# Two-layer network with differential and top-k sparse attention and product-key experts

A Trainium2 kernel in raw Bass, and a series of changes to it. Each change is traced through the code, then its result is given.

The kernel carries two tiles of 128 tokens through two layers, as four runs with a "mix" stage (attention, first normalization, expert choice) and a "close" stage (residual, gate, second normalization). In each of 32 quads per run, GPSIMD gathers four expert rows per partition into an eight-slot ring `rows`, VectorE forms dot products with `hx`, ScalarE applies Gelu and builds the diagonal matrices `dg`, and TensorE accumulates the weighted rows in `acc`. Between the quads, VectorE, ScalarE and TensorE take parts of other stages from `PLAN`, so that the attention of one run overlaps the expert loop of another. Weights stream on the sync queue through the eight-slot ring `wring`, and the other matmul outputs rotate through six PSUM banks. Everything is ordered by counted semaphores, among them one pair per bank, one per gathered row slot and one per hand-over between engines.

## The inputs

The reference program's inputs, by name, type and shape:

~~~text
x: float32 [1, 256, 1024]
p: float32 [2, 1, 256, 256]
ln_in_g: float32 [1024]
ln_in_b: float32 [1024]
w_in: float32 [2, 1024, 3396]
w_out: float32 [2, 1024, 1024]
diff_lambda: float32 [2, 4, 64]
diff_subln_g: float32 [2, 128]
ln1_g: float32 [2, 1024]
ln1_b: float32 [2, 1024]
peer_wq: float32 [2, 1024, 2048]
peer_subkeys: float32 [2, 8, 2, 128, 128]
peer_u: float32 [2, 16384, 1024]
peer_v: float32 [2, 16384, 1024]
ple_wg: float32 [2, 1024, 1024]
ple_bg: float32 [2, 1024]
ple_wp: float32 [2, 256, 1024]
ln2_g: float32 [2, 1024]
ln2_b: float32 [2, 1024]
~~~

## The kernel

This version passes the check below. Parts that the changes do not touch are left out, as marked.

~~~python
from contextlib import ExitStack
import numpy as np
import concourse.bass as bass
from concourse import mybir
F32 = mybir.dt.float32
U32 = mybir.dt.uint32
ALU = mybir.AluOpType
ACT = mybir.ActivationFunctionType
AX = mybir.AxisListType
D = 1024
T = 128
SEQ = 256
TILES = SEQ // T
DEPTH = 2
KC = D // 128
CHUNK = 64
DH = 64
DIFF_HEADS, DSA_HEADS, IDX_HEADS = 4, 8, 4
DV = 128
TOPK = 64
PH = 8
NKEYS = 128
PK = 16
HALVES = 2 * PH
SLOTS = PH * PK
NEXP = NKEYS * NKEYS
PLE = 256
EPS = 1e-5
ALPHA = (2 * DEPTH) ** 0.25
SCALE = DH ** -0.5
FAR = 3.0e33
TAKEN = -3.0e38
LAM_INIT = [0.8 - 0.6 * float(np.exp(-0.3 * i)) for i in range(DEPTH)]
OWIN = 3396
RUNS = DEPTH * TILES
def slopes(n):
    return [2.0 ** (-8.0 * (i + 1) / n) for i in range(n)]
WRING = 8
U_SQ, U_IQ, U_IW, U_V, U_WO, U_WQ = 8, 16, 19, 20, 28, 36
U_SK = U_WQ + HALVES
MIX_UNITS = U_SK + 2
CLOSE_UNITS = 8 + 2
BANKS = 6
BLOCKS = 4
BT = T // BLOCKS
QUADS = SLOTS // 4
RING = 8
GROUPS = 4
GQ = QUADS // GROUPS
GS = SLOTS // GROUPS
P_IN, P_LN1, P_LN2, P_BG, P_PAR, PROWS = 0, 2, 6, 10, 12, 16
S_PAR, S_G, S_B, S_BG = range(4)
class Run:
    def __init__(self, stage, n):
        self.stage, self.n, self.layer, self.tile = stage, n, n // TILES, n % TILES
        self.keys = T * (self.tile + 1)
        self.key = (stage, n)
MIX = [Run("mix", n) for n in range(RUNS)]
CLOSE = [Run("close", n) for n in range(RUNS)]
def score_banks(run, name, heads):
    per = 512 // run.keys
    return [f"{name}{i}" for i in range(2 * (heads // 2 // per))]
# ... lines 63 to 93 left out
MIX_PLAN = [
# ... lines 95 to 111 left out
CLOSE_PLAN = [
# ... lines 113 to 115 left out
START_PE = ("T par idx dq0 dq1 dk0 dk1 ds sq0 sq1 sk0 sk1 dv0 dv1 ss dpt sv0 dpv sv1 spt spv gb mT mix0a mix0b mix1a mix1b "
            "h1T pq0a pq0b ps0 pq1a pq1b ps1 pq2a pq2b perm0").split()
START_ACT = ("embed0 embed1 rows T par idx dq1 dk1 ds exps sq1 sk1 dv1 dpt dpv sexp sv1 spt rms gb mT norm1 move h1T pq0b ps0 "
             "pq1b ps1 pq2b C0").split()
START_DVE = "embed0 embed1 ds wts sel0 sel1 far ss rms rms2 merge norm1 A0 B0 C0 perm0 A1".split()
FIRST_PLAN = [
# ... lines 122 to 125 left out
CLOSE_SHIFT = 6
FIRST_SHIFT = 5
def make_plan():
# ... lines 129 to 131 left out
    plan["DVE"][0] = [(0, p, MIX[0]) for p in START_DVE]
    def lay(phase, rows, run, shift):
        for part, *quads in rows:
            for e, q in zip(("PE", "ACT", "DVE"), quads):
                if q is not None:
                    q += shift
                    plan[e][phase + q // QUADS].append((q % QUADS, part, run))
# ... lines 139 to 152 left out
PLAN = make_plan()
def pe_order():
    for phase in range(RUNS + 2):
        if 1 <= phase <= RUNS:
            if phase == 1:
                yield "hx0", MIX[0]
            yield "hx1", MIX[phase - 1]
        for q, part, run in PLAN["PE"][phase]:
            yield part, run
        if 1 <= phase < RUNS:
            yield "hx0", MIX[phase]
def count_uses():
    bank, unit, b, u = {}, {}, 0, 0
    for part, run in pe_order():
        for name in banks_of(run, part):
            bank[run.key, name] = (b % BANKS, b // BANKS)
            b += 1
        for k in units_of(part):
            unit[run.key, k] = (u % WRING, u // WRING)
            u += 1
    return bank, unit
BANK, UNIT = count_uses()
class Count:
    def __init__(self, sem):
        self.sem, self.n = sem, 0
    def one(self):
        self.n += 1
        return 1
def build(nc, t):
# ... lines 182 to 184 left out
    with ctx:
        def sb(name, shape, dt=F32):
            return ctx.enter_context(nc.sbuf_tensor(name, shape, dt))
        def sem(name):
            return ctx.enter_context(nc.semaphore(name))
# ... lines 190 to 225 left out
        g_of = sb("g_of", [128, 2, SLOTS])
        dots, gel = sb("dots", [128, RING]), sb("gel", [128, RING])
        acc = ctx.enter_context(nc.psum_tensor("acc", [128, D], F32))
        banks = [ctx.enter_context(nc.psum_tensor(f"bank{i}", [128, 512], F32)) for i in range(BANKS)]
# ... lines 230 to 235 left out
        bank_taken = [sem(f"bank_taken{i}") for i in range(BANKS)]
        row_landed = [sem(f"row_landed{i}") for i in range(RING)]
        h_ready, x1_ready, h_moved, h1_ready = sem("h_ready"), sem("x1_ready"), sem("h_moved"), sem("h1_ready")
        rows_ready, par_ready, gb_ready, far_done = sem("rows_ready"), sem("par_ready"), sem("gb_ready"), sem("far_done")
        dmax_ready, dexp_ready, lamsum_ready, lamexp_ready = (
            sem(n) for n in ("dmax_ready", "dexp_ready", "lamsum_ready", "lamexp_ready"))
        iscore_ready, dw_ready, smax_ready, sexp_ready = (
            sem(n) for n in ("iscore_ready", "dw_ready", "smax_ready", "sexp_ready"))
        ms_ready, rms_ready, mixed_ready = sem("ms_ready"), sem("rms_ready"), sem("mixed_ready")
        var_ready, rstd_ready = sem("var_ready"), sem("rstd_ready")
        best_ready, gexp_ready, chosen_ready, rows_picked = (
            sem(n) for n in ("best_ready", "gexp_ready", "chosen_ready", "rows_picked"))
        hx_ready, acc_taken, res_ready, blended = sem("hx_ready"), sem("acc_taken"), sem("res_ready"), sem("blended")
        idg_ready, dot_ready, gelu_done, dg_ready, quad_done = (
            sem(n) for n in ("idg_ready", "dot_ready", "gelu_done", "dg_ready", "quad_done"))
        zeroed, ple_done = sem("zeroed"), sem("ple_done")
        dve_link = sem("dve_link")
        out_stored = sem("out_stored")
        block = ctx.enter_context(nc.Block())
        def walk(engine, part_of, quad_of, turn_of=None):
            for phase in range(RUNS + 2):
                todo = PLAN[engine][phase]
                if not 1 <= phase <= RUNS:
                    for _, part, run in todo:
                        part_of(part, run)
                    if phase == 0 and turn_of is not None:
                        turn_of("early", 0)
                    continue
                if turn_of is not None:
                    turn_of("turn", phase - 1)
                for q in range(QUADS):
                    for at, part, run in todo:
                        if at == q:
                            part_of(part, run)
                    if q == QUADS - 1 and turn_of is not None and phase < RUNS:
                        turn_of("early", phase)
                    quad_of(phase - 1, q)
        def full_at(run, name):
            b, before = BANK[run.key, name]
            return bank_full[b], before + 1
        def taken_at(run, name):
            b, before = BANK[run.key, name]
            return bank_taken[b], before + 1
        def bank_of(run, name):
            b, _ = BANK[run.key, name]
            return banks[b], bank_taken[b]
        def sc_flat(a, b):
            return sc[:].rearrange("p a k -> p (a k)")[:, a:b]
# ... lines 284 to 287 left out
        for part, run in pe_order():
            for k in units_of(part):
                name = (closes if run.stage == "mix" else closes_c).get(k)
                if name is None:
                    n_used += 1
                    unit_done[UNIT[run.key, k]] = (unit_used, n_used)
                else:
                    unit_done[UNIT[run.key, k]] = full_at(run, name)
        @block.sync
        def _(sp):
# ... lines 298 to 300 left out
            sp.dma_start(ident[:], fixed_d[:, 0:128]).then_inc(fixed_landed, 16)
            sp.dma_start(ident_a[:], fixed_d[:, 128:256]).then_inc(fixed_landed, 16)
            sp.dma_start(spread[:].rearrange("p a k -> p (a k)"), fixed_d[:, 256:768]).then_inc(fixed_landed, 16)
            sp.dma_start(ident32[:], fixed_d[:, 768:800]).then_inc(fixed_landed, 16)
            sp.dma_start(steps16[:].rearrange("p a k -> p (a k)"), fixed_d[:, 800:832]).then_inc(fixed_landed, 16)
            sp.dma_start(prm[:], prm_d).then_inc(prm_landed, 16)
            def unit(run, k):
                slot, before = UNIT[run.key, k]
                if before > 0:
                    sp.wait_ge(*unit_done[slot, before - 1])
                table = wmix_d if run.stage == "mix" else wclose_d
                sp.dma_start(wring[:, slot, :], table[run.layer, k]).then_inc(unit_landed[slot], 16)
            for part, run in pe_order():
                n = run.n
                if part == "par":
                    if n:
                        sp.wait_ge(far_done, n)
                    sp.dma_start(tilec[:, :, 0:run.keys], tilec_d[run.tile][:, :, 0:run.keys]).then_inc(tilec_landed, 16)
                if part == "dk0" and run is MIX[0]:
                    sp.dma_start(hx[:, 1, :], x_d[1]).then_inc(x1_landed, 16)
                if part == "g0a":
                    if n:
                        sp.wait_ge(ple_done, n)
                    sp.dma_start(pT[:].rearrange("p a k -> p (a k)"), pT_d[run.layer, run.tile]).then_inc(pT_landed, 16)
                if part == "rT" and n == RUNS - 1:
                    sp.wait_ge(blended, n)
                    sp.dma_start(out_d[0], h[:]).then_inc(out_stored, 16)
                for k in units_of(part):
                    unit(run, k)
            sp.wait_ge(blended, RUNS)
            sp.dma_start(out_d[1], h1[:]).then_inc(out_stored, 16)
            sp.wait_ge(out_stored, 16 * TILES)
        @block.gpsimd
        def _(pool):
            for phase in range(RUNS):
                for q in range(QUADS):
                    if q % GQ == 0:
                        pool.wait_ge(rows_picked, GROUPS * phase + q // GQ + 1)
                    for c in range(BLOCKS):
                        k = 4 * (QUADS * phase + q) + c
                        slot = k % RING
                        if k >= RING and c == 0:
                            pool.wait_ge(quad_done, (k - RING) // BLOCKS + 1)
                        pool.indirect_dma_start(
                            out=rows[:, slot, :], out_offset=None, in_=uv_d[phase // TILES],
                            in_offset=bass.IndirectOffsetOnAxis(ap=rows_of[:, phase % 2, 4 * q + c:4 * q + c + 1], axis=0),
                        ).then_inc(row_landed[slot], 16)
        @block.scalar
        def _(act):
            A = nc.scalar.activation
            def take(run, name, out, cols=slice(0, 512), func=ACT.Copy, last=True):
                act.wait_ge(*full_at(run, name))
                bk, taken = bank_of(run, name)
                src = bk[:, cols]
                if len(out.shape) == 3:
                    src = src.rearrange("p (c t) -> p c t", c=out.shape[1])
                ins = A(out, src, func)
                if last:
                    ins.then_inc(taken, 1)
                return ins
            def root():
                roots.one()
                act.wait_ge(var_ready, roots.n)
                A(rstd[:, 2:3], rstd[:, 1:2], ACT.Sqrt).then_inc(rstd_ready, 1)
            roots = Count(rstd_ready)
            def quarter(buf, i):
                return buf[:, 4 * i:4 * i + 4, :].rearrange("p c t -> p (c t)")
            def all_blocks(buf):
                return buf[:].rearrange("p c t -> p (c t)")
            def chooser(i, row):
                return A(selrow[:, i, :], ident[0:PROWS, row:row + 1].broadcast_to([PROWS, 128]), ACT.Copy)
            def part_of(part, run):
                n, tile = run.n, run.tile
                cols = slice(tile * T, tile * T + T)
                if part in ("embed0", "embed1"):
                    root()
                if part == "rows":
                    if n == 0:
                        act.wait_ge(fixed_landed, 80)
                    chooser(S_PAR, P_PAR + run.layer)
                    chooser(S_G, P_LN1 + 2 * run.layer)
# ... lines 382 to 389 left out
                if part == "par":
                    take(run, "par", dpar[:], slice(0, 4 * DH + DV), last=False).then_inc(par_ready, 1)
                    act.wait_ge(par_ready, n + 1)
                    act.sem_inc(taken_at(run, "par")[0], 1)
                if part == "idx":
                    take(run, "iqk", all_blocks(iqT), slice(0, 256), last=False)
                    take(run, "iqk", ikT[:, cols], slice(256, 384))
                    take(run, "iw", iw[:], slice(0, IDX_HEADS))
# ... lines 398 to 402 left out
                    take(run, "sq", all_blocks(sqT))
                if part == "sk1":
                    take(run, "sk", skT[:, :, cols])
                if part == "dv1":
                    take(run, "dv", val[:, tile, 0:512])
                if part == "sv1":
                    take(run, "sv", val[:, tile, 512:D])
                if part == "ds":
                    w = 2 * run.keys
                    for i in range(2):
                        take(run, f"ix{i}", all_blocks(probsT)[:, w * i:w * i + w], slice(0, w), func=ACT.Relu)
                if part == "exps":
                    act.wait_ge(lamsum_ready, 2 * (n + 1))
                    A(lamw[:, 2:4], lamw[:, 0:2], ACT.Exp).then_inc(lamexp_ready, 1)
                    act.wait_ge(dmax_ready, n + 1)
                    for i in range(8):
                        A(ex[:, i, 0:run.keys], sc[:, i, 0:run.keys], ACT.Exp, bias=nmx[:, i:i + 1], scale=SCALE,
                          accum_out=den[:, i:i + 1]).then_inc(dexp_ready, 1)
                if part == "dpt":
                    act.wait_ge(iscore_ready, n + 1)
                    for i in range(tile + 1):
                        take(run, f"dpt{i}", quarter(probsT, i))
                if part == "dpv":
                    take(run, "dpv", mixed[:, 0:512])
                if part == "sexp":
                    act.wait_ge(smax_ready, n + 1)
                    for i in range(8):
                        A(ex[:, i, 0:run.keys], sc[:, i, 0:run.keys], ACT.Exp, bias=snmx[:, i:i + 1], scale=SCALE,
# ... lines 431 to 434 left out
                if part == "rms":
                    act.wait_ge(ms_ready, n + 1)
                    A(ssq[:, 4:8], ssq[:, 0:4], ACT.Sqrt).then_inc(rms_ready, 1)
                if part == "gb":
                    if run.stage == "close":
                        act.wait_ge(chosen_ready, GROUPS * min(n + 2, RUNS))
                    for i in range(4):
                        ins = take(run, f"gb{i}", sc_flat(512 * i, 512 * i + 512))
                    gbs.one()
                    act.wait_ge(*taken_at(run, "gb3"))
                    act.sem_inc(gb_ready, 1)
                if part == "mT":
                    for i in range(2):
# ... lines 448 to 450 left out
                if part == "move":
                    act.wait_ge(x1_ready, 1)
                    act.wait_ge(*full_at(run, "mix1"))
                    A(h[:], hx[:, 0, :], ACT.Copy).then_inc(h_moved, 1)
                if part == "h1T":
                    for i in range(2):
                        take(run, f"h1T{i}", quarter(xT, i))
                if part[:2] == "pq" and part[3] == "b":
                    g = int(part[2])
                    take(run, f"pq{g}", quarter(probsT, g))
# ... lines 461 to 463 left out
                if part[0] == "C":
                    act.wait_ge(best_ready, GROUPS * n + int(part[1]) + 1)
                    A(gexp[:], gexp[:], ACT.Exp).then_inc(gexp_ready, 1)
                if part == "res" and run.n == RUNS - 1:
                    taking(run)
                if part == "rT":
                    for i in range(2):
                        take(run, f"rT{i}", quarter(xT, i))
                if part in ("g0b", "g1b"):
                    i = int(part[1])
                    take(run, f"gate{i}", mixed[:, 512 * i:512 * i + 512], func=ACT.Sigmoid)
            gbs = Count(gb_ready)
            def taking(run):
                act.wait_ge(quad_done, QUADS * (run.n + 1))
                for i in range(2):
                    ins = A(res[:, 512 * i:512 * i + 512], acc[:, 512 * i:512 * i + 512], ACT.Copy)
                ins.then_inc(acc_taken, 1)
            def turn_of(when, phase):
                if when == "early":
                    return
                run = MIX[phase]
                if phase == 0:
                    act.wait_ge(h_moved, 1)
                else:
                    act.wait_ge(dot_ready, 4 * QUADS * phase)
                for i in range(8):
                    if phase and i == 4:
                        taking(CLOSE[phase - 1])
                    c, half = i // 2, i % 2
                    act.wait_ge(*full_at(run, f"hx{i}"))
                    take(run, f"hx{i}", hx[:, c, 512 * half:512 * half + 512])
                    if half:
                        act.wait_ge(*taken_at(run, f"hx{i}"))
                        act.sem_inc(hx_ready, 1)
            def quad_of(phase, q):
                Q = QUADS * phase + q
                for pair in range(2):
                    s = (4 * Q + 2 * pair) % RING
                    act.wait_ge(dot_ready, 4 * Q + 2 * pair + 2)
                    A(gel[:, s:s + 2], dots[:, s:s + 2], ACT.Gelu).then_inc(gelu_done, 1)
                    act.wait_ge(idg_ready, Q + 1)
                    act.wait_ge(gelu_done, 2 * Q + pair + 1)
                    for j in range(2):
                        A(dg[:, s + j, :], idg[:, Q % 2, 2 * pair + j, :], ACT.Identity, scale=gel[:, s + j:s + j + 1]
                          ).then_inc(dg_ready, 1)
            walk("ACT", part_of, quad_of, turn_of)
        @block.vector
        def _(dve):
            V = nc.vector
            L = Count(dve_link)
            norms = Count(var_ready)
            def settle(back=0):
                dve.wait_ge(L.sem, L.n - back)
            def norm(srcs, out, g_of_half, b_of_half, gb_wait):
                for i in range(2):
                    V.bn_stats(stats[:, i, :], srcs[i]).then_inc(L.sem, L.one())
                settle()
                V.bn_aggr(mv[:], stats[:].rearrange("p a s -> p (a s)")).then_inc(L.sem, L.one())
                settle()
                V.tensor_scalar(rstd[:, 0:1], mv[:, 1:2], EPS, None, ALU.add).then_inc(L.sem, L.one())
                settle()
                V.reciprocal(rstd[:, 1:2], rstd[:, 0:1]).then_inc(var_ready, norms.one())
                dve.wait_ge(*gb_wait)
                for i in range(2):
                    cols = slice(512 * i, 512 * i + 512)
                    V.scalar_tensor_tensor(out[:, cols], srcs[i], mv[:, 0:1], g_of_half(i), ALU.subtract, ALU.mult
                                           ).then_inc(L.sem, L.one())
                settle()
                dve.wait_ge(rstd_ready, norms.n)
                for i in range(2):
                    cols = slice(512 * i, 512 * i + 512)
                    ins = V.scalar_tensor_tensor(out[:, cols], out[:, cols], rstd[:, 2:3], b_of_half(i), ALU.mult, ALU.add)
                    if i == 0:
                        ins.then_inc(L.sem, L.one())
                return ins
            def gain(i):
                return sc_flat(512 * i, 512 * i + 512)
            def shift(i):
                return sc_flat(D + 512 * i, D + 512 * i + 512)
            def half_of(buf, i):
                return buf[:, 512 * i:512 * i + 512]
# ... lines 545 to 561 left out
            def pick(run, times):
                for i in range(times):
                    V.max(m8[:], iscore[:, 0:run.keys]).then_inc(L.sem, L.one())
                    settle()
                    V.match_replace(iscore[:, 0:run.keys], m8[:], iscore[:, 0:run.keys], TAKEN).then_inc(L.sem, L.one())
                    settle()
            def part_of(part, run):
# ... lines 569 to 577 left out
                if part == "ds":
# ... lines 579 to 586 left out
                    for i, name in enumerate(names):
                        bk, taken = bank_of(run, name)
                        dve.wait_ge(*full_at(run, name))
                        for a in range(per):
                            hd, m = per * (i // 2) + a, i % 2
                            ins = V.tensor_tensor_reduce(out=sc[:, 2 * hd + m, 0:nk], in0=bk[:, nk * a:nk * a + nk],
                                                         in1=tilec[:, hd, 0:nk], scale=1.0, scalar=-3.0e38,
                                                         op0=ALU.add, op1=ALU.max, accum_out=mx[:, 2 * hd + m:2 * hd + m + 1])
                            ins.then_inc(*((L.sem, L.one()) if a < per - 1 else (taken, 1)))
                    settle()
                    for name in names:
# ... lines 598 to 600 left out
                    for i in range(IDX_HEADS):
# ... lines 602 to 604 left out
                        ins = V.scalar_tensor_tensor(iscore[:, 0:nk], relu[:, nk * i:nk * i + nk], iw[:, j:j + 1],
                                                     tilec[:, 5, 0:nk] if i == 0 else iscore[:, 0:nk], ALU.mult, ALU.add)
                        if i < IDX_HEADS - 1:
                            ins.then_inc(L.sem, L.one())
                            settle()
                    ins.then_inc(iscore_ready, 1)
                if part == "wts":
                    dve.wait_ge(lamexp_ready, n + 1)
                    V.tensor_tensor(lamw[:, 4:5], lamw[:, 3:4], lamw[:, 2:3], ALU.subtract).then_inc(L.sem, L.one())
                    settle()
                    V.tensor_scalar(lamw[:, 5:6], lamw[:, 4:5], -LAM_INIT[run.layer], None, ALU.add).then_inc(L.sem, L.one())
                    dve.wait_ge(dexp_ready, 8 * (n + 1))
                    V.reciprocal(rden[:], den[:]).then_inc(L.sem, L.one())
                    settle()
                    V.tensor_scalar(nmx[:], rden[:], lamw[:, 5:6], None, ALU.mult).then_inc(L.sem, L.one())
                    settle()
                    for hd in range(DIFF_HEADS):
                        V.tensor_scalar(ex[:, 2 * hd + 1, 0:nk], ex[:, 2 * hd + 1, 0:nk], nmx[:, 2 * hd + 1:2 * hd + 2],
                                        None, ALU.mult).then_inc(L.sem, L.one())
                    for hd in range(DIFF_HEADS):
                        settle(DIFF_HEADS - 1)
                        ins = V.scalar_tensor_tensor(sc[:, hd, 0:nk], ex[:, 2 * hd, 0:nk], rden[:, 2 * hd:2 * hd + 1],
                                                     ex[:, 2 * hd + 1, 0:nk], ALU.mult, ALU.add)
                        if hd < DIFF_HEADS - 1:
                            ins.then_inc(L.sem, L.one())
                    ins.then_inc(dw_ready, 1)
                if part in ("sel0", "sel1"):
                    if part == "sel0":
                        dve.wait_ge(iscore_ready, n + 1)
                    pick(run, TOPK // 16)
                if part == "far":
                    V.tensor_scalar(far[:, 0:nk], iscore[:, 0:nk], TAKEN, FAR, ALU.not_equal, ALU.mult).then_inc(L.sem, L.one())
                    settle()
                    V.tensor_tensor(far[:, 0:nk], far[:, 0:nk], tilec[:, 4, 0:nk], ALU.add).then_inc(far_done, 1)
                    dve.wait_ge(far_done, n + 1)
                if part == "ss":
# ... lines 641 to 644 left out
                    for i, name in enumerate(names):
                        bk, taken = bank_of(run, name)
                        dve.wait_ge(*full_at(run, name))
                        for a in range(per):
                            hd = 2 * (per * (i // 2) + a) + i % 2
                            ins = V.scalar_tensor_tensor(sc[:, hd, 0:nk], far[:, 0:nk], -slope[hd] / SCALE,
                                                         bk[:, nk * a:nk * a + nk], ALU.mult, ALU.add)
                            ins.then_inc(*((L.sem, L.one()) if a < per - 1 else (taken, 1)))
                    settle()
                    for name in names:
# ... lines 655 to 658 left out
                if part == "rms":
                    dve.wait_ge(*taken_at(run, "dpv"))
                    for hd in range(DIFF_HEADS):
                        cols = mixed[:, DV * hd:DV * hd + DV]
                        V.tensor_tensor_reduce(out=res[:, DV * hd:DV * hd + DV], in0=cols, in1=cols, scale=1.0, scalar=0.0,
                                               op0=ALU.mult, op1=ALU.add, accum_out=ssq[:, hd:hd + 1]).then_inc(L.sem, L.one())
                    settle()
                    V.tensor_scalar(ssq[:, 4:8], ssq[:, 0:4], 1.0 / DV, EPS, ALU.mult, ALU.add).then_inc(L.sem, L.one())
                    settle()
                    V.reciprocal(ssq[:, 0:4], ssq[:, 4:8]).then_inc(ms_ready, 1)
                if part == "rms2":
# ... lines 670 to 672 left out
                    for hd in range(DIFF_HEADS):
                        cols = mixed[:, DV * hd:DV * hd + DV]
                        V.scalar_tensor_tensor(cols, cols, ssq[:, hd:hd + 1], dpar[:, 4 * DH:], ALU.mult, ALU.mult).then_inc(L.sem, L.one())
                    settle()
                if part == "merge":
# ... lines 678 to 681 left out
                    dve.wait_ge(*full_at(run, "spv"))
                    V.tensor_tensor(mixed[:, 512:D].rearrange("p (h e) -> p h e", e=DH),
                                    bk[:].rearrange("p (h e) -> p h e", e=DH),
                                    srd[:, :, None].broadcast_to([128, 8, DH]), ALU.mult).then_inc(taken, 1)
                    dve.wait_ge(*taken_at(run, "spv"))
                    dve.sem_inc(mixed_ready, 1)
                if part == "norm1":
                    gbs.one()
                    srcs = []
                    for i in range(2):
                        dve.wait_ge(*full_at(run, f"mix{i}"))
                        srcs.append(bank_of(run, f"mix{i}")[0][:])
                    norm(srcs, h1, gain, shift, (gb_ready, gbs.n)).then_inc(h1_ready, 1)
                    for i in range(2):
                        dve.sem_inc(taken_at(run, f"mix{i}")[0], 1)
                    dve.wait_ge(h1_ready, n + 1)
                if part[0] in "ABC" and part[1:].isdigit():
                    choose(part[0], int(part[1]), run)
                if part[:4] == "perm":
                    g = int(part[4])
                    bk, taken = bank_of(run, part)
                    dve.wait_ge(*full_at(run, part))
                    src = bk[:, 0:2 * GS].rearrange("p (c w i) -> p w i c", c=BLOCKS, w=2)
                    at = slice(GS * g, GS * g + GS)
                    V.tensor_copy(rows_of[:, n % 2, at].rearrange("p (i c) -> p i c", c=BLOCKS), src[:, 0]).then_inc(rows_picked, 1)
                    V.tensor_copy(g_of[:, n % 2, at].rearrange("p (i c) -> p i c", c=BLOCKS), src[:, 1]).then_inc(taken, 1)
                    dve.wait_ge(*taken_at(run, part))
                if part == "blend":
                    gbs.one()
                    for i in range(2):
                        cols = slice(512 * i, 512 * i + 512)
                        dve.wait_ge(*taken_at(run, f"gate{i}"))
                        dve.wait_ge(*full_at(run, f"ple{i}"))
                        bk, taken = bank_of(run, f"ple{i}")
                        V.tensor_tensor(mixed[:, cols], mixed[:, cols], bk[:], ALU.mult).then_inc(taken, 1)
                        dve.wait_ge(*taken_at(run, f"ple{i}"))
                        V.tensor_tensor(res[:, cols], res[:, cols], mixed[:, cols], ALU.add).then_inc(L.sem, L.one())
                        settle()
                    out = h1 if n == RUNS - 1 else h
                    norm([half_of(res, 0), half_of(res, 1)], out, gain, shift, (gb_ready, gbs.n)).then_inc(blended, 1)
                    if run.layer == 0:
                        dve.wait_ge(blended, n + 1)
                        dve.sem_inc(h_ready, 1)
            lamsums = Count(lamsum_ready)
            keys = ex[:].rearrange("p a k -> p (a k)").rearrange("p (c k) -> p c k", k=NKEYS)
            cand = sc[:].rearrange("p h (a b) -> p h a b", a=PK)
            chosens = Count(chosen_ready)
            def choose(step, g, run):
                n = run.n
                if step == "A":
                    dve.wait_ge(*taken_at(run, f"ps{g}"))
                    top16([(keys[:, c, :], v16[:, c, :], i16[:, c, :]) for c in range(4 * g, 4 * g + 4)])
                    V.tensor_copy(i16f[:, 4 * g:4 * g + 4, :], i16[:, 4 * g:4 * g + 4, :]).then_inc(L.sem, L.one())
                if step == "B":
                    for hd in (2 * g, 2 * g + 1):
                        V.tensor_tensor(cand[:, hd], v16[:, 2 * hd, :, None].broadcast_to([128, PK, PK]),
                                        v16[:, 2 * hd + 1, None, :].broadcast_to([128, PK, PK]), ALU.add).then_inc(L.sem, L.one())
                    settle()
                    top16([(sc[:, 2 * g + i, :], best[:, i, :], pos[:, i, :]) for i in range(2)])
# ... lines 741 to 770 left out
            def quad_of(phase, q):
                Q = QUADS * phase + q
                if Q >= 2:
                    dve.wait_ge(dg_ready, 4 * (Q - 1))
                V.tensor_tensor(idg[:, Q % 2], ident32[:, None, :].broadcast_to([128, 4, BT]),
                                g_of[:, phase % 2, 4 * q:4 * q + 4, None].broadcast_to([128, 4, BT]), ALU.mult).then_inc(idg_ready, 1)
                for c in range(BLOCKS):
                    k = 4 * Q + c
                    s = k % RING
                    if q == 0:
                        dve.wait_ge(hx_ready, BLOCKS * phase + c + 1)
                    dve.wait_ge(row_landed[s], 16 * (k // RING + 1))
                    V.tensor_tensor_reduce(out=rows[:, s, 0:D], in0=rows[:, s, 0:D], in1=hx[:, c, :], scale=1.0, scalar=0.0,
                                           op0=ALU.mult, op1=ALU.add, accum_out=dots[:, s:s + 1]).then_inc(dot_ready, 1)
            dve.wait_ge(fixed_landed, 80)
            walk("DVE", part_of, quad_of)
        @block.tensor
        def _(pe):
            MM = nc.tensor.matmul
            def bank(run, name):
                b, before = BANK[run.key, name]
                if before > 0:
                    pe.wait_ge(bank_taken[b], before)
                return banks[b], bank_full[b]
            def unit(run, k):
                slot, before = UNIT[run.key, k]
                pe.wait_ge(unit_landed[slot], 16 * (before + 1))
                return wring[:, slot, :]
            def transposes(run, names, src, per=4):
                for i, name in enumerate(names):
                    bk, full = bank(run, name)
                    for k in range(per):
                        ins = nc.tensor.transpose(bk[:, T * k:T * k + T], src(per * i + k), ident[:])
                    ins.then_inc(full, 1)
            def by_columns(run, name, units, first, last):
                bk, full = bank(run, name) if units[0] == first else (bank_of(run, name)[0], bank_full[BANK[run.key, name][0]])
                for k in units:
                    w = unit(run, k)
                    at = k - first
                    for c in range(KC):
                        ins = MM(bk[:, T * at:T * at + T], w[:, T * c:T * c + T], xT[:, c, :], start=(c == 0), stop=(c == KC - 1))
                    if k == last:
                        ins.then_inc(full, 1)
                    else:
                        ins.then_inc(unit_used, 1)
# ... lines 816 to 829 left out
            def part_of(part, run):
# ... lines 831 to 837 left out
                if part == "par":
                    pe.wait_ge(rows_ready, n + 1 + max(0, n - 1))
                    bk, full = bank(run, "par")
                    MM(bk[:, 0:4 * DH + DV], selrow[:, S_PAR, :], prm[:, 0:4 * DH + DV], start=True, stop=True).then_inc(full, 1)
                if part == "idx":
                    pe.wait_ge(*taken_at(run, "hT1"))
# ... lines 844 to 911 left out
                if part == "gb":
                    pe.wait_ge(rows_ready, n + 1 + (max(0, n - 1) if run.stage == "mix" else min(n + 2, RUNS)))
                    if run is MIX[0]:
                        pe.wait_ge(prm_landed, 16)
# ... lines 916 to 945 left out
                if part[:4] == "perm":
# ... lines 947 to 949 left out
                    for c in range(BLOCKS):
                        for a in range(4):
                            ins = MM(bk[BT * a:BT * a + BT, 16 * c:16 * c + 16], ident[:, BT * c:BT * c + BT],
                                     chosen[:].rearrange("p w (i a) -> p w i a", a=4)[:, :, :, a], start=True, stop=True)
                    ins.then_inc(full, 1)
                if part == "rT":
                    pe.wait_ge(acc_taken, n + 1)
                    transposes(run, ["rT0", "rT1"], lambda c: res[:, T * c:T * c + T])
                if part in ("g0a", "g0b", "g1a", "g1b"):
                    i = int(part[1])
                    if part == "g0a":
                        pe.wait_ge(*taken_at(run, "rT1"))
                        pe.wait_ge(rows_ready, n + 1 + min(n + 2, RUNS))
                    by_tokens(run, f"gate{i}", units_of(part), 4 * i, (selrow[:, S_BG, :], prm[:, 512 * i:512 * i + 512]))
                if part == "ple":
                    pe.wait_ge(pT_landed, 16 * (n + 1))
                    for i in range(2):
                        bk, full = bank(run, f"ple{i}")
                        w = unit(run, 8 + i)
                        for c in range(2):
                            ins = MM(bk[:], pT[:, c, :], w[:, 512 * c:512 * c + 512], start=(c == 0), stop=(c == 1))
                        ins.then_inc(full, 1)
                    pe.wait_ge(*full_at(run, "ple1"))
                    pe.sem_inc(ple_done, 1)
            def turn_of(when, phase):
                run = MIX[phase]
                for i in range(6) if when == "early" else range(6, 8):
                    if i == 0:
                        pe.wait_ge(h1_ready, phase + 1)
                    bk, full = bank(run, f"hx{i}")
                    MM(bk[:], spread[:, i // 2, :], h1[:, 512 * (i % 2):512 * (i % 2) + 512], start=True, stop=True).then_inc(full, 1)
                if when == "turn":
                    if phase:
                        pe.wait_ge(acc_taken, phase)
                    for i in range(2):
                        MM(acc[:, 512 * i:512 * i + 512], ident_a[:], h1[:, 512 * i:512 * i + 512], start=True, stop=False,
                           skip_group_check=True)
            def quad_of(phase, q):
                Q = QUADS * phase + q
                pe.wait_ge(dg_ready, 4 * Q + BLOCKS)
                for i in range(2):
                    for c in range(BLOCKS):
                        s = (4 * Q + c) % RING
                        ins = MM(acc[BT * c:BT * c + BT, 512 * i:512 * i + 512], dg[:, s, :],
                                 rows[:, s, D + 512 * i:D + 512 * i + 512], start=False, stop=False, skip_group_check=True)
                ins.then_inc(quad_done, 1)
            pe.wait_ge(fixed_landed, 80)
            walk("PE", part_of, quad_of, turn_of)
def kernel(x, p, ln_in_g, ln_in_b, w_in, w_out, diff_lambda, diff_subln_g, ln1_g, ln1_b, peer_wq, peer_subkeys,
           peer_u, peer_v, ple_wg, ple_bg, ple_wp, ln2_g, ln2_b):
    import concourse.bacc as bacc
    from concourse.bass_utils import run_bass_kernel_spmd
    def a(v):
        return np.asarray(v)
    def column_block(w):
        return w.reshape(KC, 128, 128).transpose(1, 0, 2).reshape(128, D)
    def halves(w):
        k = w.shape[0] // 256
        return [w[256 * q:256 * q + 256, 512 * i:512 * i + 512].reshape(2, 128, 512).transpose(1, 0, 2).reshape(128, D)
                for i in range(w.shape[1] // 512) for q in range(k)]
    w_in, w_out, peer_wq, peer_subkeys = a(w_in), a(w_out), a(peer_wq), a(peer_subkeys)
    ple_wg, ple_wp = a(ple_wg), a(ple_wp)
    wmix, wclose = [], []
    for i in range(DEPTH):
        w = w_in[i]
        dq, dk, dv, sq, sk, sv = (w[:, 512 * j:512 * j + 512] for j in range(6))
        iq, ik, iwc = w[:, 3072:3328], w[:, 3328:3392], w[:, 3392:OWIN]
        cols = np.concatenate([dq, dk, sq, sk, iq, ik, ik, iwc, np.zeros((D, 128 - IDX_HEADS), w.dtype)], axis=1)
        units = [column_block(cols[:, 128 * b:128 * b + 128]) for b in range(U_V)]
        units += halves(dv) + halves(sv) + halves(w_out[i])
        units += [column_block(peer_wq[i][:, 128 * b:128 * b + 128]) for b in range(HALVES)]
        keys = peer_subkeys[i].reshape(HALVES, NKEYS, 128)
        units += [keys[8 * g:8 * g + 8].transpose(2, 0, 1).reshape(128, D) for g in range(2)]
        wmix.append(np.stack(units))
        wclose.append(np.stack(halves(ple_wg[i]) + halves(ple_wp[i])))
    uv = np.concatenate([a(peer_u), a(peer_v)], axis=2)
    prm = np.zeros((PROWS, D), np.float32)
    prm[P_IN], prm[P_IN + 1] = a(ln_in_g), a(ln_in_b)
    for i in range(DEPTH):
        prm[P_LN1 + 2 * i], prm[P_LN1 + 2 * i + 1] = a(ln1_g)[i], a(ln1_b)[i]
        prm[P_LN2 + 2 * i], prm[P_LN2 + 2 * i + 1] = a(ln2_g)[i], a(ln2_b)[i]
        prm[P_BG + i] = a(ple_bg)[i]
        prm[P_PAR + i, 0:4 * DH] = a(diff_lambda)[i].reshape(-1)
        prm[P_PAR + i, 4 * DH:4 * DH + DV] = a(diff_subln_g)[i]
    pT = a(p).reshape(DEPTH, TILES, T, 2, 128).transpose(0, 1, 4, 3, 2).reshape(DEPTH, TILES, 128, 2 * T)
    pos_q, pos_k = np.arange(SEQ)[:, None], np.arange(SEQ)[None, :]
    dist = np.abs(pos_q - pos_k).astype(np.float64)
    seen = pos_k < (pos_q // CHUNK + 1) * CHUNK
    tilec = [np.where(seen, -s * dist / SCALE, -FAR) for s in slopes(DIFF_HEADS)] + [dist, np.where(seen, 0.0, -1e30)]
    tilec = np.stack(tilec, axis=1).astype(np.float32).reshape(TILES, T, 6, SEQ)
    eye = np.eye(128)
    spread = [np.tile(eye[:, BT * c:BT * c + BT], (1, 4)) for c in range(BLOCKS)]
    fixed = np.concatenate([eye, ALPHA * eye, *spread, np.tile(np.eye(BT), (4, 1)), np.tile(np.arange(PK), (128, 1)),
                            np.tile(PK * np.arange(PK), (128, 1))], axis=1).astype(np.float32)
    arrays = {"x": a(x).reshape(TILES, T, D), "uv0": uv[0], "uv1": uv[1], "wmix": np.stack(wmix), "wclose": np.stack(wclose),
              "prm": prm, "pT": pT, "tilec": tilec, "fixed": fixed}
    arrays = {k: np.ascontiguousarray(v) for k, v in arrays.items()}
    nc = bacc.Bacc("TRN2", target_bir_lowering=False, num_devices=1)
    t = {k: nc.dram_tensor(k + "_dram", v.shape, F32, kind="ExternalInput").ap() for k, v in arrays.items()}
    t["uv"] = [t["uv0"], t["uv1"]]
    t["out"] = nc.dram_tensor("out_dram", (TILES, T, D), F32, kind="ExternalOutput").ap()
    build(nc, t)
    r = run_bass_kernel_spmd(nc, [{k + "_dram": v for k, v in arrays.items()}], core_ids=[0])
    return r.results[0]["out_dram"].reshape(1, SEQ, D)
~~~

## The check

Each version is built for the chip and then run in the instruction-level simulator with its race detector on. The run must end, and the outputs must be finite and agree with the reference within bounds. A version can fail by a data race (a PSUM bank conflict among them), a semaphore race, a deadlock, NaN or inf, wrong values, a read of memory that it has not written, or a refusal by the build. The simulator fills memory that was never written with NaN and refuses most reads of bytes that still belong to an earlier tile.

## Change 1, to the kernel above

~~~diff
--- before.py
+++ after.py
@@ -246,8 +246,8 @@
         best_ready, gexp_ready, chosen_ready, rows_picked = (
             sem(n) for n in ("best_ready", "gexp_ready", "chosen_ready", "rows_picked"))
         hx_ready, acc_taken, res_ready, blended = sem("hx_ready"), sem("acc_taken"), sem("res_ready"), sem("blended")
-        idg_ready, dot_ready, gelu_done, dg_ready, quad_done = (
-            sem(n) for n in ("idg_ready", "dot_ready", "gelu_done", "dg_ready", "quad_done"))
+        idg_ready, dot_ready, gelu_done, dg_ready, pair_done = (
+            sem(n) for n in ("idg_ready", "dot_ready", "gelu_done", "dg_ready", "pair_done"))
         zeroed, ple_done = sem("zeroed"), sem("ple_done")
         dve_link = sem("dve_link")
         out_stored = sem("out_stored")
@@ -310,6 +310,7 @@
                     sp.wait_ge(*unit_done[slot, before - 1])
                 table = wmix_d if run.stage == "mix" else wclose_d
                 sp.dma_start(wring[:, slot, :], table[run.layer, k]).then_inc(unit_landed[slot], 16)
+            stored = []
             for part, run in pe_order():
                 n = run.n
                 if part == "par":
@@ -339,8 +340,8 @@
                     for c in range(BLOCKS):
                         k = 4 * (QUADS * phase + q) + c
                         slot = k % RING
-                        if k >= RING and c == 0:
-                            pool.wait_ge(quad_done, (k - RING) // BLOCKS + 1)
+                        if k >= RING and c % 2 == 0:
+                            pool.wait_ge(pair_done, (k - RING) // 2 + 1)
                         pool.indirect_dma_start(
                             out=rows[:, slot, :], out_offset=None, in_=uv_d[phase // TILES],
                             in_offset=bass.IndirectOffsetOnAxis(ap=rows_of[:, phase % 2, 4 * q + c:4 * q + c + 1], axis=0),
@@ -474,7 +475,7 @@
                     take(run, f"gate{i}", mixed[:, 512 * i:512 * i + 512], func=ACT.Sigmoid)
             gbs = Count(gb_ready)
             def taking(run):
-                act.wait_ge(quad_done, QUADS * (run.n + 1))
+                act.wait_ge(pair_done, 2 * QUADS * (run.n + 1))
                 for i in range(2):
                     ins = A(res[:, 512 * i:512 * i + 512], acc[:, 512 * i:512 * i + 512], ACT.Copy)
                 ins.then_inc(acc_taken, 1)
@@ -986,13 +987,14 @@
                            skip_group_check=True)
             def quad_of(phase, q):
                 Q = QUADS * phase + q
-                pe.wait_ge(dg_ready, 4 * Q + BLOCKS)
-                for i in range(2):
-                    for c in range(BLOCKS):
-                        s = (4 * Q + c) % RING
-                        ins = MM(acc[BT * c:BT * c + BT, 512 * i:512 * i + 512], dg[:, s, :],
-                                 rows[:, s, D + 512 * i:D + 512 * i + 512], start=False, stop=False, skip_group_check=True)
-                ins.then_inc(quad_done, 1)
+                for pair in range(2):
+                    pe.wait_ge(dg_ready, 4 * Q + 2 * pair + 2)
+                    for i in range(2):
+                        for c in range(2 * pair, 2 * pair + 2):
+                            s = (4 * Q + c) % RING
+                            ins = MM(acc[BT * c:BT * c + BT, 512 * i:512 * i + 512], dg[:, s, :],
+                                     rows[:, s, D + 512 * i:D + 512 * i + 512], start=False, stop=False, skip_group_check=True)
+                    ins.then_inc(pair_done, 1)
             pe.wait_ge(fixed_landed, 80)
             walk("PE", part_of, quad_of, turn_of)
 def kernel(x, p, ln_in_g, ln_in_b, w_in, w_out, diff_lambda, diff_subln_g, ln1_g, ln1_b, peer_wq, peer_subkeys,
~~~

The change splits each quad's accumulate matmuls into two pairs, replaces `quad_done` by `pair_done` counted per pair, lets gathers wait per pair, and adds an empty list `stored`. Two things are to be checked: whether the Pool wait `(k - RING) // 2 + 1` covers the last reads of both `rows` slots refilled after it, and whether each `dg` slot is rewritten only after its pair's matmuls have read it.

Gather `k` fills `rows` slot `k % RING` with `RING` 8, so gathers k and k+1 refill the slots of gathers k-8 and k-7. Pool waits where `c % 2 == 0`, so k is even and those two form exactly pair (k-8)/2. PE adds one to `pair_done` on the last of a pair's four matmuls, and the Trainium skill's TensorE page has matmuls complete in program order. The count (k-8)/2+1 thus covers every read of both slots. VectorE's dots on them come earlier, through `dot_ready`, `gelu_done` and `dg_ready`.

ScalarE rewrites quad Q's `dg` pair once `dot_ready` reaches 4Q + 2·pair + 2. Those dots wait on `row_landed[s]`, for gathers that Pool issued only after `pair_done` had counted the same pair of quad Q-2, the previous reader of these `dg` slots. The rewrite follows the reads.

PE's wait on `dg_ready` grows by two per pair, matching two increments. `taking` awaits 64 per run, two pairs in each of 32 quads. Each `c` has its own 32 partitions of `acc`. An empty Python list issues no instruction.

Verdict: it passes the check.

Result: the version passed the check.

## Change 2, to the kernel above

~~~diff
--- before.py
+++ after.py
@@ -412,7 +412,7 @@
                     for i in range(2):
                         take(run, f"ix{i}", all_blocks(probsT)[:, w * i:w * i + w], slice(0, w), func=ACT.Relu)
                 if part == "exps":
-                    act.wait_ge(lamsum_ready, 2 * (n + 1))
+                    act.wait_ge(lamsum_ready, n + 1)
                     A(lamw[:, 2:4], lamw[:, 0:2], ACT.Exp).then_inc(lamexp_ready, 1)
                     act.wait_ge(dmax_ready, n + 1)
                     for i in range(8):
~~~

The change lowers the count of `lamsum_ready` that ScalarE awaits in `exps` from `2 * (n + 1)` to `n + 1`. Two things are to be checked: whether a `lamsum_ready` count of `n + 1` implies that both columns of `lamw[:, 0:2]` hold run n's sums, and whether the `Exp` write of `lamw[:, 2:4]` is ordered after the previous run's reads in `wts`.

The first `Exp` in `exps` has one tensor input, `lamw[:, 0:2]`, and the changed wait is the only one in `exps` ahead of it; `act.wait_ge(dmax_ready, n + 1)` stands behind it. VectorE counts through `lamsums = Count(lamsum_ready)`, whose `one` adds 1, and the removed count `2 * (n + 1)` takes two units per run, one for each column. Both units fall before `wts`: `START_DVE` lists `ds` ahead of `wts`, and `wts` itself waits for `lamexp_ready` from this `Exp`.

In run 0 the new wait asks for 1. The first unit meets it while the second sum can still be unwritten, and `Exp` reads both columns. The read of that sum's column of `lamw` has no order against VectorE's write. Run 1 asks for 2, which run 0 alone has posted, so it demands none of its own sums.

The write side is apart from this. `wts` reads `lamw[:, 2:4]` in its first `tensor_tensor`, and `settle()` waits for that. VectorE posts `ms_ready` behind it in `rms`, and ScalarE's `rms` of that run awaits it. The unordered read remains, a data race on `lamw`.

Verdict: it fails with a data race.

Result: the version failed with a data race.

~~~text
RaceCondition: Single-core race (core 0)
READ(lamw) without proper synchronization with prior op WRITE(lamw) which is DVE instruction #21, but this READ is only synchronized with DVE instructions through #20.
Prior Instruction I-4532 : DVE TENSOR_TENSOR_REDUCE out=[dt.float32@res_set+64:[[1024, 128], [1, 64]], dt.float32@lamw_set+1:[[8, 128], [1, 1]]] in=[dt.float32@dpar_set+128:[[384, 128], [1, 64]], dt.float32@dpar_set+192:[[384, 128], [1, 64]], 0, 1] isa_opcode=174 verify=True op_name=TENSOR_TENSOR_REDUCE rd1_en=True subdim=0 shape=CustomDveShape.TTSS imm2=0.0 row=1 perf_max=0 stateful=False 
Current Instruction I-2297 : ACT Activation wait:S[lamsum_ready]>=1 out=[dt.float32@lamw_set+2:[[8, 128], [1, 2]]] in=[dt.float32@lamw_set:[[8, 128], [1, 2]], 0, 1, 0] func=ActivationFunctionType.Exp  update:S[lamexp_ready]++1
~~~

## Change 3, on top of change 1

This one passes the check and is taken as given; later changes start from it.

~~~diff
--- before.py
+++ after.py
@@ -310,7 +310,6 @@
                     sp.wait_ge(*unit_done[slot, before - 1])
                 table = wmix_d if run.stage == "mix" else wclose_d
                 sp.dma_start(wring[:, slot, :], table[run.layer, k]).then_inc(unit_landed[slot], 16)
-            stored = []
             for part, run in pe_order():
                 n = run.n
                 if part == "par":
~~~

## Change 4, on top of change 3

~~~diff
--- before.py
+++ after.py
@@ -622,7 +622,7 @@
                         V.tensor_scalar(ex[:, 2 * hd + 1, 0:nk], ex[:, 2 * hd + 1, 0:nk], nmx[:, 2 * hd + 1:2 * hd + 2],
                                         None, ALU.mult).then_inc(L.sem, L.one())
                     for hd in range(DIFF_HEADS):
-                        settle(DIFF_HEADS - 1)
+                        settle(DIFF_HEADS - 1 if hd < DIFF_HEADS - 1 else DIFF_HEADS - 1)
                         ins = V.scalar_tensor_tensor(sc[:, hd, 0:nk], ex[:, 2 * hd, 0:nk], rden[:, 2 * hd:2 * hd + 1],
                                                      ex[:, 2 * hd + 1, 0:nk], ALU.mult, ALU.add)
                         if hd < DIFF_HEADS - 1:
@@ -717,7 +717,7 @@
                         dve.wait_ge(*taken_at(run, f"ple{i}"))
                         V.tensor_tensor(res[:, cols], res[:, cols], mixed[:, cols], ALU.add).then_inc(L.sem, L.one())
                         settle()
-                    out = h1 if n == RUNS - 1 else h
+                    out = mixed if n == 2 else h
                     norm([half_of(res, 0), half_of(res, 1)], out, gain, shift, (gb_ready, gbs.n)).then_inc(blended, 1)
                     if run.layer == 0:
                         dve.wait_ge(blended, n + 1)
~~~

The change rewrites the `settle` argument in `wts` as a conditional with equal arms, and makes `blend` write `mixed` for run 2 and `h` for every other run. Two things are to be checked: whether `h1` holds the last run's normalized result when `out_d[1]` is stored, and whether `h` holds run 2's result, unmodified, until the `out_d[0]` store has read it.

`RUNS` is 4, so the last run is n = 3: layer 1, tile 1. Its `blend` now takes `h` as `out`, and the write left to `h1` in that run is the one in `norm1`, `norm(srcs, h1, gain, shift, (gb_ready, gbs.n))`. The increment of `blended` follows `norm` whatever its target, so `sp.wait_ge(blended, RUNS)` is met and `sp.dma_start(out_d[1], h1[:])` stores values from before the experts and the gate. The second tile is wrong.

Run 2 is layer 1, tile 0, whose result belongs in `out_d[0]`. Its `blend` writes `mixed`. The store waits `sp.wait_ge(blended, n)` with n = 3, which counts runs 0 to 2, and then reads `h`. The last write into `h` from `blend` ahead of that count is run 1's: layer 0, tile 1. Run 2's values are never in `h`, so rows 0 to 127 carry another layer and another tile.

In `wts` both arms are `DIFF_HEADS - 1`, which is 3, so `settle` waits as it did. Every semaphore gets its count and both stores are issued, `out_d[0]` first, each with wrong values.

Verdict: it gives wrong values.

Result: the version gave wrong values.

~~~text
output 0 (1, 256, 1024): relative error 9.979e-01 (under 2e-2 is asked for); farthest at (0, 13, 527): -4.243844509124756 for 2.2769551277160645
~~~
